# Two-layer diffusion transformer forward pass with Fourier mixing and attention

A Trainium2 kernel in Tile, and a series of changes to it. Each change is traced through the code, then its result is given.

Layer 0 mixes tokens through a DFT, then multiplies the result `fd` by a SiLU gate whose weight products are formed for 26 blocks as 13 pairs of seven half-size units. FP32 operands are split into high and low parts and `mm3` runs three TensorE matmuls per product into PSUM tiles of one bank each. Weights arrive through `raw` (three slots) and `load` on `nc.sync`, are split into tag `ws`, and intermediate tiles live in tags `act` (34 slots), `t` (32) and `y`. The generator `ada_jobs` interleaves the modulation dot products (`gt0`, `gs1`, `sh1`) with the units and with the two output-projection sweeps. Data dependencies and slot waits are tracked automatically, while `issue_after` adds pure issue-order edges.

## The inputs

The reference program's inputs, by name, type and shape:

~~~text
x: float32 [1, 256, 2048]
c: float32 [1, 2048]
ctx: float32 [1, 256, 2048]
c_ctx: float32 [2048]
norm_g: float32 [2, 2048]
ada_w: float32 [2, 2048, 6144]
ada_b: float32 [2, 6144]
w_out: float32 [2, 4096, 2048]
fnet_w_in: float32 [1, 2048, 8192]
fnet_w_mix: float32 [1, 16, 256, 256]
attn_w_in: float32 [1, 2048, 9216]
attn_sink: float32 [1, 64]
gmlp_w_in: float32 [0, 2048, 12288]
gmlp_w_s: float32 [0, 16, 128, 128]
gmlp_b_s: float32 [0, 16, 128]
gmlp_ln_g: float32 [0, 4096]
gmlp_ln_b: float32 [0, 4096]
final_g: float32 [2048]
~~~

## The kernel

This version passes the check below. Parts that the changes do not touch are left out, as marked.

~~~python
from contextlib import ExitStack, contextmanager, nullcontext
import numpy as np
import concourse.bass as bass
import concourse.tile as tile
from concourse import mybir
from concourse._compat import with_exitstack
from concourse.masks import make_identity
F32 = mybir.dt.float32
F32R = mybir.dt.float32r
AF = mybir.ActivationFunctionType
ALU = mybir.AluOpType
AX = mybir.AxisListType
P = 128
D = 2048
KT = D // P
DB = 4096
NB = DB // P
N = 256
G = 16
GD = 256
EPS = 1e-6
@with_exitstack
def tile_dit(ctx: ExitStack, tc: tile.TileContext, a: dict, out: bass.AP):
    nc = tc.nc
    V, S, PE, GP = nc.vector, nc.scalar, nc.tensor, nc.gpsimd
    const = ctx.enter_context(tc.tile_pool(name="const", bufs=1))
    rawp = ctx.enter_context(tc.tile_pool(name="raw", bufs=3))
    wsp = ctx.enter_context(tc.tile_pool(name="ws", bufs=6))
    actp = ctx.enter_context(tc.tile_pool(name="act", bufs=34))
    pp = ctx.enter_context(tc.tile_pool(name="ps", bufs=8, space=bass.MemoryType.PSUM))
    dram = ctx.enter_context(tc.tile_pool(name="dram", bufs=1, space=bass.MemoryType.DRAM))
    def psum():
        return pp.tile([P, 512], F32, tag="ps", name="ps")
    def raw(src, q=None):
        t = rawp.tile([P, D], F32, tag="raw", name="raw")
        n = src.shape[-1]
        with tc.issue_after(last_dma[0]) if inorder[0] else nullcontext():
            last_dma[0] = (q or nc.sync).dma_start(t[:, :n], src).ins
        return t
    inorder = [False]
    last_dma = [None]
    def act(dt=F32):
        return actp.tile([P, 512], dt, tag="act", name="act")
    def cload(name, shape, q=None, pool=const):
        t = pool.tile(shape, F32, tag=name, name=name)
        (q or nc.gpsimd).dma_start(t, a[name])
        return t
    def split(h, l, src):
        S.copy(h, src)
        V.tensor_tensor(l, src, h.bitcast(F32), op=ALU.subtract)
    def half_split(t, i):
        h = wsp.tile([P, 1024], F32R, tag="ws", name="wh")
        l = wsp.tile([P, 1024], F32R, tag="ws", name="wl")
        split(h, l, t[:, i * 1024 : (i + 1) * 1024])
        return h, l
    def ws_split(t):
        return [half_split(t, i) for i in range(2)]
    def mm3(o, wh, wl, xh, xl, start, stop):
        PE.matmul(o, wh, xh, start=start, stop=False)
        PE.matmul(o, wh, xl, start=False, stop=False)
        return PE.matmul(o, wl, xh, start=False, stop=stop).ins
    def rsqrt(pool, src, w, tag):
        v = pool.tile([P, w], F32, tag=tag + "v", name=tag + "v")
        t = pool.tile([P, w], F32, tag=tag + "s", name=tag + "s")
        r = pool.tile([P, w], F32, tag=tag + "r", name=tag + "r")
        V.tensor_scalar(v, src, 1.0 / D, EPS, op0=ALU.mult, op1=ALU.add)
        GP.tensor_tensor(r, v, mhalf[:, 0:w], op=ALU.pow)
        V.tensor_tensor(t, r, r, op=ALU.mult)
        V.scalar_tensor_tensor(t, t, -0.5, v, op0=ALU.mult, op1=ALU.mult)
        V.scalar_tensor_tensor(r, t, 1.5, r, op0=ALU.add, op1=ALU.mult)
        return r
    ident = const.tile([P, P], F32, name="ident")
    make_identity(nc, ident)
    ones = const.tile([P, 1], F32, name="ones")
    GP.memset(ones, 1.0)
    mhalf = const.tile([P, 4], F32, name="mhalf")
    GP.memset(mhalf, -0.5)
    def bcast_rows(r4, dst):
        o = psum()
        for t in range(4):
            PE.matmul(o[:, t * P : (t + 1) * P], r4[:, t : t + 1].broadcast_to([P, P]), ident, start=True, stop=True)
        S.copy(dst, o)
    gs0 = const.tile([P, KT, 2], F32, name="gs0")
    sh0 = const.tile([P, KT, 2], F32, name="sh0")
    gt0 = const.tile([P, KT, 2], F32, name="gt0")
    gs1 = const.tile([P, KT, 2], F32, name="gs1")
    sh1 = const.tile([P, KT, 2], F32, name="sh1")
    gt1 = const.tile([P, KT, 1], F32, name="gt1")
# ... lines 89 to 92 left out
    c32 = const.tile([P, KT, 32], F32, name="c32")
# ... lines 94 to 96 left out
    def load_uh(g, kh, ld=raw, *until):
        return ld(a["wu"][g, kh], *until)[:, : 8 * 2 * 127].rearrange("p (k s c) -> p k s c", k=8, s=2)
    def fold_uh(v, g, kh):
        m = wsp.tile([P, 8, 127], F32, tag="ws", name="wm")
        fold_end[0] = V.tensor_tensor(m, v[:, :, 0, :], v[:, :, 1, :], op=ALU.subtract).ins
        if g < 2:
            t = wsp.tile([P, 8, 127], F32, tag="ws", name="wp")
# ... lines 104 to 111 left out
    def split_uh(v, m):
        fl = {}
        for nm, t in (("m", m), ("p", v)):
            l = wfp.tile([P, 8, 127], F32R, tag="wf", name=f"w{nm}l")
            h = wfp.tile([P, 8, 127], F32R, tag="wf", name=f"w{nm}h")
            split(h, l, t)
            fl[nm] = (h, l)
        return fl
    def load_u(g):
        return [split_uh(*f) for f in [fold_uh(load_uh(g, kh), g, kh) for kh in range(2)]]
    lay0 = ctx.enter_context(ExitStack())
    adap = lay0.enter_context(tc.tile_pool(name="ada", bufs=1))
    r_bc = adap.tile([P, 512], F32, name="r_bc")
    dsh = adap.tile([P, 2, KT // 2], F32, name="dsh")
# ... lines 126 to 129 left out
    sx = sta.enter_context(tc.tile_pool(name="sx", reuse_waits="tile", bufs=1))
    with tc.tile_pool(name="st", reuse_waits="tile", bufs=1, side="right") as st:
        xn = [sx.tile([P, D], F32, name=f"xn{t}") for t in range(4)]
        for t in range(4):
            nc.sync.dma_start(xn[t], a["x2"][t * P : (t + 1) * P, :])
        ss = st.tile([P, 4], F32, name="ss")
        rr = st.tile([P, 4], F32, name="rr")
        f0 = st.tile([P, KT, 2], F32, name="f0")
        sh16 = st.tile([P, KT, 2], F32, name="sh16")
        dump = st.tile([P, D], F32, tag="raw2", name="dump", bufs=2)
        sxd = std.enter_context(tc.tile_pool(name="sxd", reuse_waits="tile", bufs=1, side="right"))
        dm = sxd.tile([P, 2, N], F32, name="dm")
        nc.scalar.dma_start(dm, a["dmat"])
        dh = sxd.tile([P, 4, N], F32R, name="dh")
        dl = sxd.tile([P, 4, N], F32R, name="dl")
# ... lines 145 to 151 left out
        def raw_st(src, until):
            slot = min(ring, key=lambda r: r[1])
            slot[1] = until
            if slot[0] == "raw":
                return raw(src)
            t = (st if slot[0] == "raw2" else sxd).tile([P, D], F32, tag=slot[0], name=slot[0], bufs=2)
            nc.sync.dma_start(t[:, : src.shape[-1]], src)
            return t
        pe_end = [None]
        @contextmanager
        def pe_next():
            with tc.issue_after(pe_end[0]) if pe_end[0] else nullcontext():
                yield
# ... lines 165 to 167 left out
        def ada_tile(i):
            nb, which, kg = i // 8, 1 - i // 4 % 2, i % 4
            t = raw_st(a["awp"][which, nb, kg], i / 2)
            if kg == 0:
                oa[0] = psum()
            for j in range(4):
                with pe_next():
                    r = PE.matmul(oa[0][j * 32 : (j + 1) * 32, :], c32[:, kg * 4 + j, :], t[:, j * 512 : (j + 1) * 512], start=kg == 0, stop=kg == 3)
            pe_end[0] = r.ins
        def ada_rows():
            rows = st.tile([P, 512], F32, tag="rows", name="rows")
            rows_end[0] = S.copy(rows, oa[0]).ins
            return rows
        def ada_fin(nb, which, rows):
            o2 = psum()
            with pe_next():
                for j in range(4):
                    r = PE.transpose(o2[:, j * P : (j + 1) * P], rows[:, j * P : (j + 1) * P], ident)
            pe_end[0] = r.ins
            kq = slice(nb * 4, nb * 4 + 4)
            dst = (sh0, gs0)[which][:, kq, :]
            V.tensor_reduce(dst, o2.rearrange("p (a j s) -> p a s j", a=4, j=4)[:, :, 0:2, :], axis=AX.X, op=ALU.add)
            V.tensor_tensor(dst, dst, adab[:, 0, which, kq], op=ALU.add)
            if which:
                V.scalar_tensor_tensor(dst, dst, 1.0, ng[:, 0, kq], op0=ALU.add, op1=ALU.mult)
        def fix_f0(nb):
            kq = slice(nb * 4, nb * 4 + 4)
            V.tensor_scalar(sh16[:, kq], sh0[:, kq], 16.0, None, op0=ALU.mult)
            V.tensor_tensor(f0[:, kq], f0[:, kq], gs0[:, kq], op=ALU.mult)
            V.tensor_tensor(f0[:, kq], f0[:, kq], sh16[:, kq], op=ALU.add)
            for k in range(nb * 4, nb * 4 + 4):
                h, l = hx[k]
                V.tensor_copy(h[:, :, 0], f0[:, k, :])
                f0_end[0] = V.tensor_tensor(l[:, :, 0], f0[:, k, :], h[:, :, 0].bitcast(F32), op=ALU.subtract).ins
        xs, od = {}, {}
        def x_split(nb):
            for s in range(2):
                hl = [wsp.tile([P, 1024], F32R, tag="ws", name=n_) for n_ in ("xh", "xl")]
# ... lines 206 to 214 left out
        def dft_unit(k, ss_=(0, 1)):
            nb, j = k // 4, k % 4
            if k not in od:
                od[k] = psum()
            q = slice(j * P, (j + 1) * P)
            for s, tt in [(s, tt) for s in ss_ for tt in range(2)]:
                t = s * 2 + tt
                h, l = xs[nb, t]
                with pe_next():
                    r = mm3(od[k][:, s * N : (s + 1) * N], h[:, q], l[:, q], dh[:, t, :], dl[:, t, :], tt == 0, tt == 1)
            pe_end[0] = r
        def evac_dft(k):
            o = od.pop(k)
            r = act()
            S.copy(r, o)
            V.tensor_copy(f0[:, k, :], o[:, 0::N])
            hx.append(r)
        scale_end = [None]
        def scale_hx(k):
            r = hx[k]
            h, l = act(F32R), act(F32R)
            for s in range(2):
                q = slice(s * N, (s + 1) * N)
                S.activation(h[:, q], r[:, q], AF.Copy, scale=gs0[:, k, s : s + 1])
                scale_end[0] = V.scalar_tensor_tensor(l[:, q], r[:, q], gs0[:, k, s : s + 1], h[:, q].bitcast(F32), op0=ALU.mult, op1=ALU.subtract).ins
            hx[k] = (h.rearrange("p (s j) -> p s j", s=2), l.rearrange("p (s j) -> p s j", s=2))
# ... lines 241 to 283 left out
        wfp = us.enter_context(tc.tile_pool(name="wfp", reuse_waits="tile", bufs=8))
# ... lines 285 to 295 left out
        ua = us.enter_context(tc.tile_pool(name="ua", reuse_waits="tile", bufs=2))
        def load_m(g):
            m = ua.tile([P, 2, GD], F32, tag="m", name="m", bufs=1)
            nc.scalar.dma_start(m, a["wm"][g])
            mt = wsp.tile([P, 2, GD], F32, tag="ws", name="mt")
            lr = ua.tile([P, 2, GD], F32R, tag="ml", name="ml")
            mh = ua.tile([P, 2, GD], F32R, tag="mh", name="mh")
# ... lines 303 to 313 left out
            pqh = ua.tile([P, 512], F32R, tag="pqh", name="pqh")
            pql = ua.tile([P, 512], F32R, tag="pql", name="pql")
            split(pqh, pql, o)
            sp = ua.tile([96, GD], F32R, tag="sp", name="sp")
# ... lines 318 to 322 left out
        def u_step(g, nm, k):
            c0, c1 = dict(m=(128, 256), p=(0, 130))[nm]
            if k == 0:
                ou[g][nm] = psum()[0:127, 0 : 2 * (c1 - c0)].rearrange("p (s j) -> p s j", s=2)
            wh, wl = wu[g][k // 8][nm]
            h, l = hx[k]
            return mm3(ou[g][nm], wh[:, k % 8, :], wl[:, k % 8, :], h[:, :, c0:c1], l[:, :, c0:c1], k == 0, k == KT - 1)
        def sp_step(k):
            if k == 0:
                ou[0]["s"] = psum()[0:32, 0:260].rearrange("p (s j) -> p s j", s=2)
            h, l = hx[k]
            q = slice(k * 32, (k + 1) * 32)
            return mm3(ou[0]["s"], sph[:, q], spl[:, q], h[:, :, 0:130], l[:, :, 0:130], k == 0, k == KT - 1)
# ... lines 336 to 341 left out
        def fill_pe(n):
            for _ in range(n):
                g, nm, k = fill.pop(0)
                with pe_next():
                    r = sp_step(k) if nm == "s" else u_step(g, nm, k)
            pe_end[0] = r
        for p in range(8, 16):
            if p == 8:
                cst = ua.tile([P, 4, P], F32, name="cst", bufs=1)
                nc.scalar.dma_start(cst, a["cst"])
                ch = ua.tile([P, 4, P], F32R, name="ch", bufs=1)
                cl = ua.tile([P, 4, P], F32R, name="cl", bufs=1)
                mk = cload("mk", [96, G], nc.scalar, adap)
                wsr = wsp.tile([P, 512], F32, tag="ws", name="wsr")
                nc.scalar.dma_start(wsr, a["wsp"])
            opening_step(p)
            if p == 9:
# ... lines 359 to 361 left out
                spw = wsp.tile([P, 1024], F32R, tag="ws", name="spw")
# ... lines 363 to 381 left out
    fd = [dram.tile([P, 512], F32, name=f"fd{b}") for b in range(NB)]
    up = us.enter_context(tc.tile_pool(name="up", reuse_waits="tile", bufs=2))
    ft_end = [None, None]
    asp = up.tile([96, 2, 130], F32R, name="asp", bufs=1)
    for g in range(G):
# ... lines 387 to 391 left out
        if g == 0:
            am = []
            for i in range(2):
                mh = up.tile([P, 2, P], F32R, name=f"mh{i}", bufs=1)
                ml = up.tile([P, 2, P], F32R, name=f"ml{i}", bufs=1)
# ... lines 397 to 399 left out
        if g == 1:
            with tc.issue_after(f0_end[0]):
                pqh, pql, sp = load_m(g)
        elif g > 2:
            pqh, pql, sp = load_m(g)
        oa = {} if g > 1 else ou[g]
        def part(xs, ks=range(KT)):
            for nm, c0, c1 in xs:
                if nm not in oa:
                    oa[nm] = psum()[0:127, 0 : 2 * (c1 - c0)].rearrange("p (s j) -> p s j", s=2)
            for k in ks:
                for nm, c0, c1 in xs:
                    wh, wl = w[k // 8][nm]
                    h, l = hx[k]
                    r = mm3(oa[nm], wh[:, k % 8, :], wl[:, k % 8, :], h[:, :, c0:c1], l[:, :, c0:c1], k == 0, k == KT - 1)
            return r
        if 1 < g < G - 1:
            m_end = part(parts[:1])
            if g == 2:
                with tc.issue_after(f0_end[0]), tc.issue_after(m_end):
                    pqh, pql, sp = load_m(g)
        elif g == G - 1:
            mix()
            part(parts)
        if g == 0:
            ov = ou[0]["s"]
            S.copy(asp[0:32], ov)
            S.copy(asp[64:96], ov)
            pqh, pql, sp = m0
            asp_end = V.tensor_tensor(asp[32:64], ov, asp[0:32].bitcast(F32), op=ALU.subtract).ins
        mh, ml = am[g % 2]
        split(mh[0:127, :, 1:128], ml[0:127, :, 1:128], oa["m"][:, :, 1:128])
        if 0 < g < G - 1:
            mix()
        if 1 < g < G - 1:
            part(parts[1:])
        ph = up.tile([127, 2, 130], F32R, tag="aph", name="aph")
        pl = up.tile([127, 2, 130], F32R, tag="apl", name="apl")
        split(ph, pl, oa["p"])
        def mix(g=g, mh=mh, ml=ml, ph=ph, pl=pl, pqh=pqh, pql=pql, sp=sp):
            for db in range(2):
                q = slice(db * P, (db + 1) * P)
                q2 = slice(GD + db * P, GD + (db + 1) * P)
                gs_ = psum()
                gv = gs_[:, 0:256].rearrange("p (s j) -> p s j", s=2)
                mm3(gv, pqh[0:127, q2], pql[0:127, q2], mh[0:127], ml[0:127], True, True)
                gc = psum()
                gcv = gc[:, 0:260].rearrange("p (s j) -> p s j", s=2)
                PE.matmul(gcv, sp[:, q], asp, start=True, stop=False)
                mm3(gcv, pqh[0:127, q], pql[0:127, q], ph, pl, False, True)
                gsb = up.tile([P, 2, P], F32, tag="gsb", name="gsb")
                S.copy(gsb, gv)
                ft = up.tile([P, 2, N], F32, tag="ft", name="ft")
                V.tensor_tensor(ft[:, :, 0:128], gcv[:, :, 0:128], gsb, op=ALU.subtract)
                ft_end[0] = V.tensor_tensor(ft[:, :, 129:256], gcv[:, :, 1:128], gsb[:, :, 1:128], op=ALU.add).ins
                if g == G - 3:
                    ft_end[1] = ft_end[0]
                S.copy(ft[:, :, 128:129], gcv[:, :, 128:129])
                (nc.gpsimd if g < G - 1 else nc.scalar).dma_start(fd[g * 2 + db], ft.rearrange("p s j -> p (s j)"))
        if g == G - 1:
            mix()
    us.close()
    def ada_done(i):
        layer, which, dst = ((0, 2, gt0), (1, 1, gs1), (1, 0, sh1))[i]
        V.tensor_tensor(acc[:, i, 0:2], acc[:, i, 0:2], acc[:, i, 2:4], op=ALU.add)
        V.tensor_tensor(dst, acc[:, i, 0], acc[:, i, 1], op=ALU.add)
        V.tensor_tensor(dst, dst, adab[:, layer, which], op=ALU.add)
        if (layer, which) == (1, 1):
            V.scalar_tensor_tensor(dst, dst, 1.0, ng[:, 1], op0=ALU.add, op1=ALU.mult)
    wide = [None]
    def dot(o, x, y, dst):
        V.tensor_tensor_reduce(o, x, y, 1.0, 0.0, ALU.mult, ALU.add, dst)
    def ada_jobs():
        for pieces in ((0,), (1, 2)):
            for kh in range(2):
                cb = adap.tile([P, 2, 1024], F32, tag="cb", name="cb")
                with tc.issue_after(hs_end[2]):
                    nc.gpsimd.dma_start(cb, a["crow"][:, kh].broadcast_to([P, 2, 1024]))
                with tc.issue_after(hs_end[1]):
                    S.activation(cb, cb, AF.Silu)
                for i in pieces:
                    for fg in range(8):
# ... lines 482 to 488 left out
                        else:
                            for j in range(4):
                                f, kq = j // 2, j % 2
                                w = act()
                                load(w, src[:, j * 512 : (j + 1) * 512])
                                for s in range(2):
                                    dot(w if s else junk, w, cb[:, s, kq * 512 : kq * 512 + 512], acc[:, i, kh * 2 + kq, fg * 2 + f, s : s + 1])
                                if j < 3:
                                    yield
                        if kh == 1 and fg == 7:
                            ada_done(i)
                        yield
        while True:
            yield
    ada = ada_jobs()
    adat = lay0.enter_context(tc.tile_pool(name="adat", bufs=1))
    junk = adat.tile([P, 512], F32, name="junk")
    acc = adat.tile([P, 3, 4, KT, 2], F32, name="acc")
    GP.memset(acc, 0.0)
    yd = [dram.tile([P, 512], F32, name=f"yd{b}") for b in range(NB)]
    K2 = KT // 2
    with tc.tile_pool(name="tk", reuse_waits="tile", bufs=32) as tk, tc.tile_pool(name="rx", reuse_waits="tile", bufs=2) as rx:
        def tmp(dt=F32):
            return tk.tile([P, 512], dt, tag="t", name="t")
        def load(t, src):
            with tc.issue_after(last_dma[0]):
                last_dma[0] = nc.sync.dma_start(t, src).ins
        hs, rt, tt = {}, {}, {}
        hs_end = [None] * 3
        def make_hs(k):
            xt = act() if k in (0, K2) else tmp()
            hs_end[2] = nc.gpsimd.dma_start(xt, a["xT"][:, k, :]).ins
            h, l = act(F32R), act(F32R)
            for s in range(2):
                q = slice(s * N, (s + 1) * N)
                t = xt[:, q]
                with tc.issue_after(ft_end[1]):
                    V.scalar_tensor_tensor(t, t, gs0[:, k, s : s + 1], r_bc[:, q], op0=ALU.mult, op1=ALU.mult)
                hs_end[1] = S.activation(h[:, q], t, AF.Identity, bias=sh0[:, k, s : s + 1]).ins
                hs_end[0] = V.scalar_tensor_tensor(l[:, q], t, sh0[:, k, s : s + 1], h[:, q].bitcast(F32), op0=ALU.add, op1=ALU.subtract).ins
            hs[k], rt[k] = (h, l), xt
        def make_t(k):
            x, y = rt[k], rt.pop(k + K2)
            x0, x1_, y0, y1_ = x[:, 0:N], x[:, N : 2 * N], y[:, 0:N], y[:, N : 2 * N]
            V.scalar_tensor_tensor(x0, x0, dsh[:, 0, k : k + 1], x1_, op0=ALU.add, op1=ALU.subtract)
            V.scalar_tensor_tensor(x1_, y1_, dsh[:, 1, k : k + 1], x1_, op0=ALU.add, op1=ALU.subtract)
            V.scalar_tensor_tensor(y1_, y1_, sh0[:, k + K2, 1:2], x0, op0=ALU.add, op1=ALU.add)
            V.scalar_tensor_tensor(y0, y0, sh0[:, k + K2, 0:1], y1_, op0=ALU.add, op1=ALU.subtract)
            t1 = tmp(F32R)
            split(t1[:, 0:N], t1[:, N : 2 * N], x0)
            h, l = tmp(F32R), tmp(F32R)
            S.activation(h, y, AF.Copy, scale=-1.0)
            V.scalar_tensor_tensor(l, y, -1.0, h.bitcast(F32), op0=ALU.mult, op1=ALU.subtract)
            tt[k] = ((t1[:, 0:N], t1[:, N : 2 * N]), (h[:, N : 2 * N], l[:, N : 2 * N]), (h[:, 0:N], l[:, 0:N]))
        def make_t3(k):
            h, l = hs[k]
            split(h[:, N : 2 * N], l[:, N : 2 * N], rt.pop(k)[:, N : 2 * N])
        def y_load(b):
            y = tmp()
            load(y, fd[b])
            return y
        def y_store(b, y, z):
            V.tensor_tensor(y, y, z, op=ALU.mult)
            nc.gpsimd.dma_start(yd[b], y)
        def z_out(b, o):
            y, z = y_load(b), tmp()
            S.activation(z, o, AF.Silu)
            y_store(b, y, z)
        inorder[0] = True
        o4 = [psum() for _ in range(4)]
        for kp in range(K2):
            if kp % 4 == 0:
                wr = [raw(a["wz0"][kp // 4 + 2 * i]) for i in range(2)]
            w2 = []
            for i in range(2):
                make_hs(kp + K2 * i)
                if kp % 2 == 0:
                    with tc.issue_after(hs_end[0]) if kp else nullcontext(), tc.issue_after(hs_end[1]) if kp else nullcontext():
                        w2.append(half_split(wr[i], kp % 4 // 2))
            if kp % 2 == 0:
                w = w2
            for i in range(2):
                wh, wl = w[i]
                for b in range(4):
                    q = slice((kp % 2) * 512 + b * P, (kp % 2) * 512 + (b + 1) * P)
                    mm3(o4[b], wh[:, q], wl[:, q], *hs[kp + K2 * i], kp + i == 0, kp * 2 + i == KT - 1)
            if kp in (4, 6):
                with tc.issue_after(hs_end[0]), tc.issue_after(hs_end[1]):
                    make_t(kp // 2 - 2)
        nt = 2
        for b in range(4, NB - 2 * 13):
            w = ws_split(raw(a["wz"][b - 4]))
            if b == 4:
                for c in range(4):
                    z_out(c, o4[c])
            for _ in range(3):
                if nt < K2:
                    with tc.issue_after(hs_end[0]), tc.issue_after(hs_end[1]):
                        make_t(nt)
                    nt += 1
            o = psum()
            for k in range(KT):
                wh, wl = w[k // 8]
                q = slice((k % 8) * P, (k % 8 + 1) * P)
                zend = mm3(o, wh[:, q], wl[:, q], *hs[k], k == 0, k == KT - 1)
            z_out(b, o)
        for k in range(K2):
            make_t3(k)
        seq = []
        for p in range(13):
            for nm, t in (("5", 0), ("1", 1), ("2", 3), ("6", 5), ("7", 9), ("3", 11), ("4", 13)):
                if p == 0:
                    t = {"1": -2, "2": -1}.get(nm, t)
                if p == 13 - 1:
                    t = {"2": 10, "4": 11, "3": 12}.get(nm, t)
                seq.append((7 * p + t, p, nm))
        seq.sort()
        first = {}
        for n, (_, p, nm) in enumerate(seq):
            first.setdefault(p, n)
        pr, ready = {}, {}
        def wz(b, kh):
            return a["wz"][b - 4][:, kh * 1024 : (kh + 1) * 1024]
        def load_pair(p):
            b = NB - 2 * 13 + 2 * p
            rq = rawp.tile([P, D], F32, tag="raw", name="raw")
            r, q = rq[:, 0:1024], rq[:, 1024:2048]
            load(r, wz(b + 1, 0))
            load(q, wz(b, 0))
            nc.gpsimd.dma_start(out=r, in_=wz(b + 1, 1), accum_op=ALU.add)
            pr[p] = dict(b=b, r=r, q=q)
        def load_rx(p, nm):
            t = rx.tile([P, 1024], F32, tag="rx", name="rx")
            d = pr[p]
            load(t, wz(d["b"] + (nm == "4"), 1))
            d[nm] = t
        def prep(n):
            _, p, nm = seq[n]
            d = pr[p]
            src = d[{"5": "r", "6": "r", "3": "r", "1": "q", "7": "q"}.get(nm, nm)]
            ready[n] = half_split(src, 0)
            if nm in "561":
                nc.gpsimd.dma_start(out=src, in_=wz(d["b"] + (nm == "1"), int(nm == "6")), accum_op=ALU.add)
        tok = {
            "1": lambda k: [t[:, 0:N] for t in hs[k]],
            "2": lambda k: [t[:, 0:N] for t in hs[k + K2]],
            "3": lambda k: [t[:, N : 2 * N] for t in hs[k + K2]],
            "4": lambda k: tt[k][2],
            "5": lambda k: tt[k][0],
# ... lines 638 to 640 left out
        def unit(n):
            _, p, nm = seq[n]
            d = pr[p]
            wh, wl = ready.pop(n)
            o = psum()[:, 0:N]
            with tc.issue_after(zend[0]):
                for k in range(K2):
                    q = slice(k * P, (k + 1) * P)
                    r = mm3(o, wh[:, q], wl[:, q], *tok[nm](k), k == 0, k == K2 - 1)
            zend[0] = r
            lo, hi = slice(0, N), slice(N, 2 * N)
            if nm == "1":
                d["zb"] = tmp()
            elif nm == "7":
                d["zc"] = tmp()
            zb, zc = d.get("zb"), d.get("zc")
            def add(dst, x, y):
                V.tensor_tensor(dst, x, y, op=ALU.add)
            if nm == "5":
                d["n5"] = o
            elif nm == "1":
                S.copy(zb[:, lo], o)
            elif nm == "2":
                d["n2"] = o
            elif nm == "6":
                add(zb[:, hi], o, zb[:, lo])
            if nm in "26":
                d["v"] = d.get("v", 0) + 1
            if nm in "26" and d["v"] == 2:
                add(zb[:, lo], d["n2"], zb[:, lo])
            if nm == "7":
                add(zc[:, lo], o, zb[:, hi])
                add(zc[:, hi], d["n5"], zc[:, lo])
                add(zb[:, hi], d["n5"], zb[:, hi])
                S.activation(zc[:, hi], zc[:, hi], AF.Silu, scale=-1.0)
            elif nm == "3":
                add(zb[:, hi], o, zb[:, hi])
                S.activation(zb, zb, AF.Silu)
                y_store(d["b"], d["yb"], zb)
            elif nm == "4":
                add(zc[:, lo], o, zc[:, lo])
                S.activation(zc[:, lo], zc[:, lo], AF.Silu, scale=-1.0)
                y_store(d["b"] + 1, d["yc"], zc)
        zend = [zend]
        for n in range(-8, len(seq)):
# ... lines 686 to 688 left out
            m = n + 5
            if 0 <= m < len(seq) and seq[m][2] in "24":
                load_rx(*seq[m][1:])
            m = n + 4
            if 0 <= m < len(seq) and seq[m][2] in "34":
                d = pr[seq[m][1]]
                d["y" + "bc"[seq[m][2] == "4"]] = y_load(d["b"] + (seq[m][2] == "4"))
            if 0 <= n + 2 < len(seq):
                prep(n + 2)
            if n >= 0:
                unit(n)
                if seq[n][2] in "5673" and seq[n][1] < 10:
                    next(ada)
        ys = {}
        def y_in(i, new):
            for j in range(2):
                b = i * 2 + j
                ys[b] = new()
                load(ys[b], yd[b])
        for i in range(2):
            y_in(i, tmp)
    x1, sqs = [], []
    yy = {}
    with tc.tile_pool(name="yl", reuse_waits="tile", bufs=32) as yl:
        wide[0] = yl.tile([P, 1024], F32, name="junkw", bufs=1)
        def y_new():
            return yl.tile([P, 512], F32, tag="y", name="y")
        yhl = [dram.tile([2, P, 512], F32R, name=f"yhl{b}") for b in range(NB)]
        def y_back(i):
            for j in range(2):
                t = [yl.tile([P, 512], F32R, tag="y", name="yr") for _ in range(2)]
                for q in range(2):
                    nc.gpsimd.dma_start(t[q], yhl[i % 16 * 2 + j][q])
                yy[i, j] = t
        def y_split0(i):
            for j in range(2):
                h, l = act(F32R), act(F32R)
                split(h, l, ys[i * 2 + j])
                yy[i, j] = (h, l)
                for q in range(2):
                    nc.gpsimd.dma_start(yhl[i * 2 + j][q], (h, l)[q])
        def evac0(k, o):
            t = xin.pop(0)
            for s in range(2):
                q = slice(s * N, (s + 1) * N)
                V.scalar_tensor_tensor(t[:, q], o[:, q], gt0[:, k, s : s + 1], t[:, q], op0=ALU.mult, op1=ALU.add)
            x1.append(t)
            t2 = act()
            S.activation(t2, t, AF.Square)
            if 0 < k < 15:
                V.tensor_tensor(sqs[0], sqs[0], t2, op=ALU.add)
            else:
                sqs.append(t2)
        xin = []
        ada_rate = {5: 2, 10: 2, 15: 0, 16: 0, 30: 0, 31: 0, **{i: 2 for i in (17, 19, 20, 22, 24, 25, 27, 28)}}
        y_split0(0)
        for i in range(2, 4):
            y_in(i, y_new)
        for i in range(32):
            sw, kg = i // 16, i % 16
            if kg == 0:
                o = [psum() for _ in range(8)]
            w = ws_split(raw(a["wo0"][sw, kg]))
            if i < 15:
                y_split0(i + 1)
            if i < 12:
                y_in(i + 4, y_new)
            if 13 <= i < 29:
                y_back(i + 3)
            if kg >= 12:
                for k in range(sw * 8 + (kg - 12) * 2, sw * 8 + (kg - 12) * 2 + 2):
                    t = act()
                    nc.gpsimd.dma_start(t, a["xT"][:, k, :])
                    xin.append(t)
            for _ in range(ada_rate.get(i, 1)):
                next(ada)
            edge = kg in (0, 15)
            for j, b in [(j, b) for b in range(8) for j in range(2)] if edge else [(j, b) for j in range(2) for b in range(8)]:
                q = slice(b * P, (b + 1) * P)
                mm3(o[b], w[j][0][:, q], w[j][1][:, q], *yy[i, j], kg + j == 0, kg * 2 + j == NB - 1)
                if kg == 15 and j == 1:
                    evac0(sw * 8 + b, o[b])
    inorder[0] = False
    x1d = dram.tile([2, P, D], F32, name="x1d")
    gated = dram.tile([1, D], F32, name="gated")
    def x1_turn(tb, c):
        o = psum()
        for j in range(4):
            PE.transpose(o[:, j * P : (j + 1) * P], x1[c * 4 + j][:, tb * P : (tb + 1) * P], ident)
        t = act()
        S.copy(t, o)
        nc.scalar.dma_start(x1d[tb, :, c * 512 : (c + 1) * 512], t)
    for c in range(3):
        for tb in range(2):
            x1_turn(tb, c)
    r_bc1 = act()
    o = psum()
    for t in range(4):
        for i in range(2):
# ... lines 788 to 793 left out
    l1c = ctx.enter_context(tc.tile_pool(name="l1c", reuse_waits="tile", bufs=1))
# ... lines 795 to 797 left out
    nsink = l1c.tile([P, 64], F32, name="nsink")
    V.tensor_scalar(nsink, sink, -1.0, None, op0=ALU.mult)
    def roped(dst, src, tb, pool, tag="rt", eng=V):
        t2 = pool.tile([P, 512], F32, tag=tag, name="rt")
        sv = src.rearrange("p (h d) -> p h d", d=64)
        eng.tensor_tensor(dst.rearrange("p (h d) -> p h d", d=64), sv, rope[:, 0, tb, :].unsqueeze(1).broadcast_to([P, 8, 64]), op=ALU.mult)
        s4 = src.rearrange("p (h a t i) -> p h a t i", a=2, t=2, i=16)
        t4 = t2.rearrange("p (h a t i) -> p h a t i", a=2, t=2, i=16)
        sn = rope[:, 1, tb, :].rearrange("p (a t i) -> p a t i", a=2, t=2)
        for t in range(2):
            eng.tensor_tensor(t4[:, :, :, t, :], s4[:, :, :, 1 - t, :], sn[:, :, t, :].unsqueeze(1).broadcast_to([P, 8, 2, 16]), op=ALU.mult)
        eng.tensor_tensor(dst, dst, t2, op=ALU.add)
    with tc.tile_pool(name="h1", reuse_waits="tile", bufs=16) as h1p:
        hx1 = []
        v2 = [[None] * 2 for _ in range(4)]
        kT = []
        with tc.tile_pool(name="kvp", reuse_waits="tile", bufs=2) as kvp:
            gacc = kvp.tile([P, 2, KT], F32, name="gacc", bufs=1)
            ccb = []
            def gate_job(i):
                kh, fg = i // 8, i % 8
                if fg == 0:
                    cb = kvp.tile([P, 1024], F32, tag="cb", name="cb", bufs=1)
                    nc.gpsimd.dma_start(cb, a["crow"][:, kh, 0, :].broadcast_to([P, 1024]))
                    S.activation(cb, cb, AF.Silu)
                    ccb.append(cb)
                w = raw(a["adw"][3, kh, fg])
                for f in range(2):
                    wf = w[:, f * 1024 : (f + 1) * 1024]
                    dot(wf, wf, ccb[kh], gacc[:, kh, fg * 2 + f : fg * 2 + f + 1])
            hc1 = []
            for k in range(KT):
                hx = h1p.tile([P, 512], F32R, tag="h1", name="h1")
                hc = kvp.tile([P, 512], F32R, tag="h1c", name="h1c", bufs=16)
                t = kvp.tile([P, 512], F32, tag="ht", name="ht")
# ... lines 833 to 838 left out
                hc1.append(hc)
            o = [[psum() for _ in range(2)] for _ in range(4)]
            for kg in range(8):
                w = ws_split(raw(a["wkv"][kg]))
                for i in range(2):
                    gate_job(kg * 2 + i)
                for j in range(2):
                    k = kg * 2 + j
                    wh, wl = w[j]
                    for tb in range(4):
                        h = (hx1, hc1)[tb // 2][k]
                        c = (tb % 2) * P
                        for kv in range(2):
                            q = slice(kv * 512, (kv + 1) * 512)
                            mm3(o[tb][kv], h[:, c : c + P], h[:, N + c : N + c + P], wh[:, q], wl[:, q], k == 0, k == KT - 1)
            g1 = gt1.rearrange("p k s -> p (k s)")
            V.tensor_tensor(g1, gacc[:, 0], gacc[:, 1], op=ALU.add)
# ... lines 856 to 879 left out
            gr = const.tile([KT, P], F32, name="gr")
# ... lines 881 to 885 left out
        with tc.tile_pool(name="at", reuse_waits="tile", bufs=2) as at:
            kk, qq, obs, szs = {}, {}, {}, {}
            defer = []
            def w1_next():
                n = kg1[0]
                kg1[0] += 1
                if n % 2 == 0:
                    raw1[0] = raw(a["wo1a"][n // 2])
                return half_split(raw1[0], n % 2)
            def y_split(k):
                if 16 <= k < 20:
                    t = act(F32R)
                else:
                    t = (h1p if k < 16 else fin[0]).tile([P, 512], F32R, tag="h1" if k < 16 else "ys", name="ys", bufs=16)
                split(t[:, 0:N], t[:, N : 2 * N], y1[k // 2][:, (k % 2) * N : (k % 2 + 1) * N])
                yh.append(t)
            def o1_step(k, os_, wh, wl):
                while len(yh) <= min(k + 2, NB - 1) and (len(yh) < 20 or fin):
                    y_split(len(yh))
                for tb in range(2):
                    mm3(os_[tb], yh[k][:, tb * P : (tb + 1) * P], yh[k][:, N + tb * P : N + (tb + 1) * P], wh, wl, k == 0, k == NB - 1)
            slot = [0]
            def prep_kk(hk):
                kkh = at.tile([P, 512], F32R, tag="kkh", name="kkh")
                kkl = at.tile([P, 512], F32R, tag="kkl", name="kkl")
                b = (hk % 2) * 64
                src = kT[hk // 2][b : b + 64, :]
                for c in (0, 64):
                    S.copy(kkh[c : c + 64, :], src)
                for c in (0, 64):
                    GP.tensor_tensor(kkl[c : c + 64, :], src, kkh[b : b + 64, :].bitcast(F32), op=ALU.subtract)
                kk[hk] = (kkh, kkl)
# ... lines 918 to 931 left out
            def q_turn(hk, p2, qr):
# ... lines 933 to 937 left out
                qa = at.tile([P, 512], F32R, tag="qa", name="qa", bufs=4)
                qb = at.tile([P, 512], F32R, tag="qb", name="qb", bufs=4)
# ... lines 940 to 965 left out
            def prep(u):
                kind, n, i, _ = u
                if kind == "o":
                    if i == 1:
                        return None
                    return w1_next()
                src = (kind, n, i // 2)
                if src not in raws1:
                    raws1[src] = raw(a["wq"][n, i // 2] if kind == "q" else a["wz1"][n])
                return half_split(raws1[src], i % 2)
            ready = {}
            def emit_unit():
# ... lines 978 to 1005 left out
                else:
# ... lines 1007 to 1015 left out
                    if i == 1:
                        th = at.tile([P, N], F32, tag="th", name="th", bufs=3)
                        zs = at.tile([P, N], F32, tag="zs", name="zs", bufs=1)
# ... lines 1019 to 1025 left out
            def emit_y(blk):
                if blk not in szs or (blk, 1) not in obs or blk in ydone:
                    return
                ydone.add(blk)
                if blk % 2 == 0:
                    y1.append(act())
                V.scalar_tensor_tensor(y1[blk // 2][:, (blk % 2) * N : (blk % 2 + 1) * N], obs[blk, 1], 0.5, szs.pop(blk), op0=ALU.mult, op1=ALU.mult)
            def stage_s(i):
# ... lines 1034 to 1037 left out
                pt = at.tile([P, 2, 512], F32, tag="p", name="p")
                mx = at.tile([P, 2], F32, tag="mx", name="mx")
                sm = at.tile([P, 2], F32, tag="sm", name="sm")
                es = at.tile([P, 2], F32, tag="es", name="es")
# ... lines 1042 to 1057 left out
            def stage_t(pt):
                res = []
                for kp in range(2):
# ... lines 1061 to 1065 left out
                    ph = at.tile([P, 512], F32R, tag="ph", name="ph")
                    pl = at.tile([P, 512], F32R, tag="pl", name="pl")
# ... lines 1068 to 1070 left out
            def stage_o(i, pts):
# ... lines 1072 to 1079 left out
                if hh == 0:
                    obs[blk, 0] = at.tile([P, N], F32, tag="ob", name="ob", bufs=4)
                ob = obs[blk, 0]
                t = at.tile([64, N], F32, tag="ot", name="ot", bufs=1)
# ... lines 1084 to 1093 left out
            def filler():
                j = slot[0]
                slot[0] += 1
                emit_unit()
                if defer and defer[0][0] + 2 < j:
                    defer.pop(0)[1]()
# ... lines 1100 to 1112 left out
        with tc.tile_pool(name="fin", reuse_waits="tile", bufs=1) as fp:
            fin.append(fp)
            gbc = fp.tile([P, D], F32, name="gbc")
# ... lines 1116 to 1121 left out
            fg = fp.tile([P, D], F32, name="fg")
            nc.gpsimd.dma_start(fg, a["fg"].broadcast_to([P, D]))
            ss = fp.tile([P, 9], F32, name="ss")
            def evac(tb, cb, o, c0=0, c1=512, col=None):
                col = tb * 4 + cb if col is None else col
                q, qx = slice(cb * 512 + c0, cb * 512 + c1), slice(c0, c1)
                t, x = act()[:, 0 : c1 - c0], x2[tb][cb][:, qx]
                V.tensor_tensor(t, o[:, qx], gbc[:, q], op=ALU.mult)
                V.tensor_tensor(x, x, t, op=ALU.add)
                S.activation(t, x, AF.Square, accum_out=ss[:, col : col + 1])
                if cb < 3:
                    GP.tensor_tensor(x, x, fg[:, q], op=ALU.mult)
# ... lines 1134 to 1152 left out
            o = [psum() for _ in range(2)]
            def step(k, tb, wh, wl, q=slice(0, 512)):
                mm3(o[tb][:, q], yh[k][:, tb * P : (tb + 1) * P], yh[k][:, N + tb * P : N + (tb + 1) * P], wh[:, q], wl[:, q], k == 0, k == NB - 1)
            def finish(tb):
                s2 = fp.tile([P, 1], F32, tag="s2", name="s2", bufs=2)
# ... lines 1158 to 1196 left out
def _perm():
    j = np.arange(N)
    return np.where(j <= 128, j, 384 - j)
# ... lines 1200 to 1273 left out
_OUT = (N, D)
def kernel(**inputs):
    import concourse.bacc as bacc
    from concourse.bass_utils import run_bass_kernel_spmd
    inputs = {k: np.asarray(v) for k, v in inputs.items()}
    arrays = _layout(inputs)
    nc = bacc.Bacc("TRN2", target_bir_lowering=False, num_devices=1)
    aps = {k: nc.dram_tensor(f"in_{k}", v.shape, F32, kind="ExternalInput").ap() for k, v in arrays.items()}
    out = nc.dram_tensor("out_0", _OUT, F32, kind="ExternalOutput").ap()
    with tile.TileContext(nc, schedule_with_timeline_sim=True) as tc:
        tile_dit(tc, aps, out)
    r = run_bass_kernel_spmd(nc, [{f"in_{k}": v for k, v in arrays.items()}], core_ids=[0])
    return r.results[0]["out_0"][np.argsort(_perm())][None]
~~~

## The check

Each version is built for the chip and then run in the instruction-level simulator with its race detector on. The run must end, and the outputs must be finite and agree with the reference within bounds. A version can fail by a data race (a PSUM bank conflict among them), a semaphore race, a deadlock, NaN or inf, wrong values, a read of memory that it has not written, or a refusal by the build. The simulator fills memory that was never written with NaN and refuses most reads of bytes that still belong to an earlier tile. Tile gives a tile its slot at its first write; tiles of one tag take their slots in the order in which the code first writes them, while other ready work may be reordered; a deadlock over slots is found when the kernel is built.

## Change 1, to the kernel above

~~~diff
--- before.py
+++ after.py
@@ -554,7 +554,6 @@
             y, z = y_load(b), tmp()
             S.activation(z, o, AF.Silu)
             y_store(b, y, z)
-        inorder[0] = True
         o4 = [psum() for _ in range(4)]
         for kp in range(K2):
             if kp % 4 == 0:
@@ -573,8 +572,7 @@
                     q = slice((kp % 2) * 512 + b * P, (kp % 2) * 512 + (b + 1) * P)
                     mm3(o4[b], wh[:, q], wl[:, q], *hs[kp + K2 * i], kp + i == 0, kp * 2 + i == KT - 1)
             if kp in (4, 6):
-                with tc.issue_after(hs_end[0]), tc.issue_after(hs_end[1]):
-                    make_t(kp // 2 - 2)
+                make_t(kp // 2 - 2)
         nt = 2
         for b in range(4, NB - 2 * 13):
             w = ws_split(raw(a["wz"][b - 4]))
~~~

The change drops `inorder[0] = True`, so `raw` loads no longer issue behind `last_dma[0]`, and calls `make_t(kp // 2 - 2)` without its two `issue_after` guards. Two things are to be checked: whether the `raw` loads and the `load` calls on `nc.sync` keep an order in which every awaited slot is freed, and whether `make_t` updates the `xt` tiles only after `make_hs` has read them.

`raw` still stores its transfer in `last_dma[0]`, and `load` still runs under `tc.issue_after(last_dma[0])`. Every `load` stays behind the transfer traced before it; only the edge from a `raw` back to its predecessor is gone. A `raw` that moves forward occupies a `raw` slot and none of `t`, `act` or `rx`. Each tag is granted in code order, with `rq` of `load_pair` included in `raw`, so neither it nor a `load` traced behind it takes a slot from an earlier tile. In this loop `wr` holds two of three slots, last read by `half_split` at `kp` 2 and 6, before the next `raw` is traced. Every awaited slot is still freed.

`make_t` runs with `k` 0 at `kp` 4 and `k` 1 at `kp` 6. `make_hs` read `rt[0]`, `rt[8]`, `rt[1]` and `rt[9]` at `kp` 0 and 1. The in-place writes carry write-after-read dependencies on those reads, which need no issue edge. At `kp` 6 tag `t` holds 12 `xt` tiles and six results, 18 of 32.

Verdict: it passes the check.

Result: the version passed the check.

## Change 2, on top of change 1

~~~diff
--- before.py
+++ after.py
@@ -493,8 +493,6 @@
                                 load(w, src[:, j * 512 : (j + 1) * 512])
                                 for s in range(2):
                                     dot(w if s else junk, w, cb[:, s, kq * 512 : kq * 512 + 512], acc[:, i, kh * 2 + kq, fg * 2 + f, s : s + 1])
-                                if j < 3:
-                                    yield
                         if kh == 1 and fg == 7:
                             ada_done(i)
                         yield
@@ -554,6 +552,7 @@
             y, z = y_load(b), tmp()
             S.activation(z, o, AF.Silu)
             y_store(b, y, z)
+        inorder[0] = True
         o4 = [psum() for _ in range(4)]
         for kp in range(K2):
             if kp % 4 == 0:
@@ -581,8 +580,7 @@
                     z_out(c, o4[c])
             for _ in range(3):
                 if nt < K2:
-                    with tc.issue_after(hs_end[0]), tc.issue_after(hs_end[1]):
-                        make_t(nt)
+                    make_t(nt)
                     nt += 1
             o = psum()
             for k in range(KT):
@@ -695,7 +693,7 @@
                 prep(n + 2)
             if n >= 0:
                 unit(n)
-                if seq[n][2] in "5673" and seq[n][1] < 10:
+                if seq[n][2] in "6":
                     next(ada)
         ys = {}
         def y_in(i, new):
@@ -721,10 +719,8 @@
         def y_split0(i):
             for j in range(2):
                 h, l = act(F32R), act(F32R)
-                split(h, l, ys[i * 2 + j])
+                split(h, l, ys[i % 16 * 2 + j])
                 yy[i, j] = (h, l)
-                for q in range(2):
-                    nc.gpsimd.dma_start(yhl[i * 2 + j][q], (h, l)[q])
         def evac0(k, o):
             t = xin.pop(0)
             for s in range(2):
@@ -738,7 +734,7 @@
             else:
                 sqs.append(t2)
         xin = []
-        ada_rate = {5: 2, 10: 2, 15: 0, 16: 0, 30: 0, 31: 0, **{i: 2 for i in (17, 19, 20, 22, 24, 25, 27, 28)}}
+        ada_rate = {2: 2, 5: 2, 8: 2, 11: 2, 15: 0, 16: 0, 19: 2, 22: 2, 25: 2, 28: 2, 30: 0, 31: 0}
         y_split0(0)
         for i in range(2, 4):
             y_in(i, y_new)
@@ -747,12 +743,10 @@
             if kg == 0:
                 o = [psum() for _ in range(8)]
             w = ws_split(raw(a["wo0"][sw, kg]))
-            if i < 15:
+            if i < 31:
                 y_split0(i + 1)
-            if i < 12:
-                y_in(i + 4, y_new)
-            if 13 <= i < 29:
-                y_back(i + 3)
+            if i < 14:
+                y_in((i + 4) % 16, y_new)
             if kg >= 12:
                 for k in range(sw * 8 + (kg - 12) * 2, sw * 8 + (kg - 12) * 2 + 2):
                     t = act()
~~~

The change coarsens and reschedules `ada_jobs`, removes the guards from `make_t(nt)`, puts `inorder[0] = True` back, and replaces the `yhl` round trip with a second split of `ys`. Two things are to be checked: whether `gt0`, `gs1` and `sh1` are complete before they are read, and whether the tag `y` slots hold every `ys` tile that `y_split0` reads in both sweeps.

`ada_jobs` has 3 pieces × 2 `kh` × 8 `fg`, 48 steps. Unit "6" occurs once per pair, giving 13 calls, and each now emits all four `j`. `ada_rate` gives 28 indices at least one call and eight of them a second, 36 more, so 49 calls cover 48 steps. `gt0` needs 16 steps, reached at `i` 2, and `evac0` first reads it at `i` 15. Step 48 falls at `i` 28, which completes `gs1` and `sh1` before layer 1.

`y_in` fills four tag `y` tiles before the sweep and 28 in it, exactly the 32 slots, so none is recycled. At `i` 12 and 13 the index `(i + 4) % 16` reloads `ys[0]` to `ys[3]`; `y_split0(16)` and `y_split0(17)` read them at `i` 15 and 16. The `tk` copies end with `y_split0(1)` at `i` 0. Splits run to index 31, so each `yy[i, j]` exists. In the second sweep tag `act` holds at most eight split tiles, 16 `x1` and `xin` tiles and two squares, 26 of 34.

`make_t(nt)` peaks at 32 of 32 `t` slots, and its in-place writes wait for the `make_hs` reads by data dependency.

Verdict: it passes the check.

Result: the version passed the check.

## Change 3, on top of change 2

~~~diff
--- before.py
+++ after.py
@@ -638,44 +638,36 @@
             _, p, nm = seq[n]
             d = pr[p]
             wh, wl = ready.pop(n)
-            o = psum()[:, 0:N]
+            bank = {"5": "z", "3": "z", "2": "y"}.get(nm, "x")
+            if nm in "152":
+                d[bank] = psum()[:, 0:N]
+            o = d[bank]
             with tc.issue_after(zend[0]):
                 for k in range(K2):
                     q = slice(k * P, (k + 1) * P)
-                    r = mm3(o, wh[:, q], wl[:, q], *tok[nm](k), k == 0, k == K2 - 1)
+                    r = mm3(o, wh[:, q], wl[:, q], *tok[nm](k), k == 0 and nm in "152", k == K2 - 1)
             zend[0] = r
+            if nm in "15":
+                d["zb" if nm == "1" else "zc"] = tmp()
+            zb, zc = d.get("zb"), d.get("zc")
             lo, hi = slice(0, N), slice(N, 2 * N)
             if nm == "1":
-                d["zb"] = tmp()
+                S.copy(zb[:, lo], o)
+            elif nm == "5":
+                S.copy(zc[:, hi], o)
+            elif nm == "2":
+                V.tensor_tensor(zb[:, lo], o, zb[:, lo], op=ALU.add)
+            elif nm == "6":
+                S.copy(zb[:, hi], o)
             elif nm == "7":
-                d["zc"] = tmp()
-            zb, zc = d.get("zb"), d.get("zc")
-            def add(dst, x, y):
-                V.tensor_tensor(dst, x, y, op=ALU.add)
-            if nm == "5":
-                d["n5"] = o
-            elif nm == "1":
-                S.copy(zb[:, lo], o)
-            elif nm == "2":
-                d["n2"] = o
-            elif nm == "6":
-                add(zb[:, hi], o, zb[:, lo])
-            if nm in "26":
-                d["v"] = d.get("v", 0) + 1
-            if nm in "26" and d["v"] == 2:
-                add(zb[:, lo], d["n2"], zb[:, lo])
-            if nm == "7":
-                add(zc[:, lo], o, zb[:, hi])
-                add(zc[:, hi], d["n5"], zc[:, lo])
-                add(zb[:, hi], d["n5"], zb[:, hi])
+                V.tensor_tensor(zc[:, hi], o, zc[:, hi], op=ALU.add)
                 S.activation(zc[:, hi], zc[:, hi], AF.Silu, scale=-1.0)
             elif nm == "3":
-                add(zb[:, hi], o, zb[:, hi])
+                V.tensor_tensor(zb[:, hi], o, zb[:, hi], op=ALU.add)
                 S.activation(zb, zb, AF.Silu)
                 y_store(d["b"], d["yb"], zb)
-            elif nm == "4":
-                add(zc[:, lo], o, zc[:, lo])
-                S.activation(zc[:, lo], zc[:, lo], AF.Silu, scale=-1.0)
+            else:
+                S.activation(zc[:, lo], o, AF.Silu, scale=-1.0)
                 y_store(d["b"] + 1, d["yc"], zc)
         zend = [zend]
         for n in range(-8, len(seq)):
@@ -705,17 +697,10 @@
             y_in(i, tmp)
     x1, sqs = [], []
     yy = {}
-    with tc.tile_pool(name="yl", reuse_waits="tile", bufs=32) as yl:
+    with tc.tile_pool(name="yl", reuse_waits="tile", bufs=28) as yl:
         wide[0] = yl.tile([P, 1024], F32, name="junkw", bufs=1)
         def y_new():
             return yl.tile([P, 512], F32, tag="y", name="y")
-        yhl = [dram.tile([2, P, 512], F32R, name=f"yhl{b}") for b in range(NB)]
-        def y_back(i):
-            for j in range(2):
-                t = [yl.tile([P, 512], F32R, tag="y", name="yr") for _ in range(2)]
-                for q in range(2):
-                    nc.gpsimd.dma_start(t[q], yhl[i % 16 * 2 + j][q])
-                yy[i, j] = t
         def y_split0(i):
             for j in range(2):
                 h, l = act(F32R), act(F32R)
@@ -745,8 +730,8 @@
             w = ws_split(raw(a["wo0"][sw, kg]))
             if i < 31:
                 y_split0(i + 1)
-            if i < 14:
-                y_in((i + 4) % 16, y_new)
+            if i < 12:
+                y_in(i + 4, y_new)
             if kg >= 12:
                 for k in range(sw * 8 + (kg - 12) * 2, sw * 8 + (kg - 12) * 2 + 2):
                     t = act()
~~~

The change lets several units accumulate in shared PSUM tiles `x`, `y` and `z`, rewrites the combining steps, cuts `yl` to 28 slots, and ends the reload of the first `ys` tiles. Two things are to be checked: whether each read of `d[bank]` sees exactly the products its output needs, and whether `ys[0]` to `ys[3]`, allocated from `tk`, remain readable for the second sweep without blocking `yl` slots.

Unit "1" starts bank `x`, and "6", "7", "4" add to it, at offsets 1 (-2 in the first pair), 5, 9 and 13 (11 in the last pair). Bank `z` takes "5" then "3"; `y` takes "2". On the chip, the reads see 1, 1+6, 1+6+7 and 1+6+7+4 on `x` and 5 and 5+3 on `z`, which give the sums the replaced adds formed. At most five of eight PSUM slots are live.

`tk` spans 32 × 2 = 64 KiB per partition. `yl` opens where `tk` closed and needs 4 KiB for `junkw` plus 28 × 2, 60 KiB, so at least two of `ys[0]` to `ys[3]` lie under it. They are now last read by `y_split0(16)` and `y_split0(17)`.

A first write there, by `junkw` or a `y_in` load, waits for those reads. A stopped load halts the `last_dma` chain; a stopped `junkw` halts the dots, whose pieces then keep their slots, so that later transfers of the chain wait. The dots keep the single `cb` slot, and the next `cb` transfer waits on it. `y_split0(16)` follows `y_split0(15)` in tag `act`, which needs the stopped chain: a circle.

Verdict: it deadlocks.

Result: the version deadlocked.

~~~text
DeadlockException: Deadlock detected!
Tile cb_8179 (needed by I-8180, InstDMACopy from kernel.py::477) is waiting for a slot of tag 'cb' (without tag= or offset=, a tile's tag is its name) of pool 'ada' (bufs=1); all of that tag's slots are held by cb_6844.
If the tiles on a line above must be live at the same time, raise bufs= for their tag or give some of them another tag.
  line 1260, in kernel: with tile.TileContext(nc, schedule_with_timeline_sim=True) as tc:
~~~

## Change 4, on top of change 2

~~~diff
--- before.py
+++ after.py
@@ -552,7 +552,6 @@
             y, z = y_load(b), tmp()
             S.activation(z, o, AF.Silu)
             y_store(b, y, z)
-        inorder[0] = True
         o4 = [psum() for _ in range(4)]
         for kp in range(K2):
             if kp % 4 == 0:
@@ -709,13 +708,6 @@
         wide[0] = yl.tile([P, 1024], F32, name="junkw", bufs=1)
         def y_new():
             return yl.tile([P, 512], F32, tag="y", name="y")
-        yhl = [dram.tile([2, P, 512], F32R, name=f"yhl{b}") for b in range(NB)]
-        def y_back(i):
-            for j in range(2):
-                t = [yl.tile([P, 512], F32R, tag="y", name="yr") for _ in range(2)]
-                for q in range(2):
-                    nc.gpsimd.dma_start(t[q], yhl[i % 16 * 2 + j][q])
-                yy[i, j] = t
         def y_split0(i):
             for j in range(2):
                 h, l = act(F32R), act(F32R)
~~~

The change drops `inorder[0] = True`, so `raw` loads lose their `issue_after(last_dma[0])`, and deletes `yhl` and `y_back`. Two things are to be checked: whether `raw` loads that may be reordered against `load` calls on `nc.sync` still leave every slot wait satisfiable, and whether no remaining code reads `yhl` or calls `y_back`.

Without `inorder[0]`, `raw` uses `nullcontext()` but still records itself in `last_dma[0]`; `load` keeps its `issue_after`. With tag `raw` granted in code order, a `load` therefore never passes an earlier `raw`, while a `raw`, and a `load` traced behind it, can pass earlier loads. Such a `raw` reads only an input array and takes only a `raw` slot, and such a `load` takes its slot in the code order of its tag. That tag has three slots granted in code order, shared with `rq`, whose first write is a `load`, so a later `raw` cannot be served before an earlier `rq`. The other earlier loads wait on `t`, `rx`, `act` or `y` slots, none of which a `raw` holds. The splits that follow an early `raw` draw on the six `ws` slots, also in code order, so an earlier split keeps its claim. No wait can come to depend on a later transfer.

The only writer of `yhl` was `y_split0` before its store loop went, and the sweep calls `y_split0(i + 1)` for `i < 31` and `y_in` for `i < 14`, with no `y_back`. Both sweeps take `yy[i, j]` from `act` tiles split from `ys[i % 16 * 2 + j]`. Nothing reads the deleted names.

Verdict: it passes the check.

Result: the version passed the check.

## Change 5, to the kernel above

~~~diff
--- before.py
+++ after.py
@@ -583,8 +583,7 @@
                     z_out(c, o4[c])
             for _ in range(3):
                 if nt < K2:
-                    with tc.issue_after(hs_end[0]), tc.issue_after(hs_end[1]):
-                        make_t(nt)
+                    make_t(nt)
                     nt += 1
             o = psum()
             for k in range(KT):
@@ -642,7 +641,10 @@
             _, p, nm = seq[n]
             d = pr[p]
             wh, wl = ready.pop(n)
-            o = psum()[:, 0:N]
+            bank = {"5": "z", "3": "z", "2": "y"}.get(nm, "x")
+            if nm in "152":
+                d[bank] = psum()[:, 0:N]
+            o = d[bank]
             with tc.issue_after(zend[0]):
                 for k in range(K2):
                     q = slice(k * P, (k + 1) * P)
~~~

The change removes the guards from `make_t(nt)` and makes units of a pair reuse PSUM tiles `x`, `y` and `z`, each unit still starting at `k == 0`. Two things are to be checked: whether every result in `d[bank]`, `n5` and `n2` included, is consumed before the next unit restarts that tile, and whether `make_t` gets its tag `t` slots without holding up work that frees them.

Bank `x` serves units "1", "6", "7" and "4" at offsets 1, 5, 9 and 13; the last pair has "4" at 11 and the first has "1" at -2, the same order. Each unit's copy or add out of `x` is traced inside that unit, before the next one restarts it. `n5` stays in `z` until unit "7" at offset 9 reads it twice; "3" restarts `z` at 11, or 12 in the last pair. `n2` sits in `y`, which only "2" writes. The restarts wait for these reads as write-after-read on one tile. Each tile is a whole bank, so the bits cleared at `k == 0` (the Trainium skill's PSUM page) belong to no other bank. Two pairs keep at most five of eight slots.

After the `kp` loop tag `t` holds 13 `xt` tiles and six results, 19. Each `make_t(nt)` adds three and frees `rt[nt + 8]`, so `make_t(7)` needs 29 + 3, exactly 32. The `z_out` tiles before it are freed by `y_store`, which needs no `t` tile of `make_t`.

Verdict: it passes the check.

Result: the version passed the check.

## Change 6, on top of change 2

~~~diff
--- before.py
+++ after.py
@@ -616,7 +616,7 @@
         def load_rx(p, nm):
             t = rx.tile([P, 1024], F32, tag="rx", name="rx")
             d = pr[p]
-            load(t, wz(d["b"] + (nm == "4"), 1))
+            nc.sync.dma_start(t, wz(d["b"] + (nm == "4"), 1))
             d[nm] = t
         def prep(n):
             _, p, nm = seq[n]
@@ -638,7 +638,10 @@
             _, p, nm = seq[n]
             d = pr[p]
             wh, wl = ready.pop(n)
-            o = psum()[:, 0:N]
+            bank = {"5": "z", "3": "z", "2": "y"}.get(nm, "x")
+            if nm in "152":
+                d[bank] = psum()[:, 0:N]
+            o = d[bank]
             with tc.issue_after(zend[0]):
                 for k in range(K2):
                     q = slice(k * P, (k + 1) * P)
@@ -709,13 +712,6 @@
         wide[0] = yl.tile([P, 1024], F32, name="junkw", bufs=1)
         def y_new():
             return yl.tile([P, 512], F32, tag="y", name="y")
-        yhl = [dram.tile([2, P, 512], F32R, name=f"yhl{b}") for b in range(NB)]
-        def y_back(i):
-            for j in range(2):
-                t = [yl.tile([P, 512], F32R, tag="y", name="yr") for _ in range(2)]
-                for q in range(2):
-                    nc.gpsimd.dma_start(t[q], yhl[i % 16 * 2 + j][q])
-                yy[i, j] = t
         def y_split0(i):
             for j in range(2):
                 h, l = act(F32R), act(F32R)
~~~

The change issues the `load_rx` transfer directly on `nc.sync` outside the `last_dma` chain, shares PSUM tiles among a pair's units, and deletes `yhl` and `y_back`. Two things are to be checked: whether the `rx` load can take any place in the `nc.sync` queue without a circular slot wait, and whether each value in `d[bank]` is read before a later unit's `k == 0` matmul overwrites it.

The `rx` tiles are requested by `load_rx` five units ahead and read by `half_split` in `prep` two units ahead. The tag has two slots granted in code order, so a load waits only for the split of the tile two before it. That split needs one of three `ws` pairs, freed by matmuls of units traced earlier, and none of those needs a later `rx` tile. The transfer reads only the input `wz` and no longer touches `last_dma`, so the `load` chain neither waits for it nor loses an edge between its own members. Wherever the transfer lands, its slot wait ends.

On `x` the units run "1", "6", "7", "4", and each one's copy or add out of `o` is traced in that unit, before the next `k == 0` matmul. `n5` in `z` is read in unit "7" at offset 9, ahead of "3" at 11 or 12. `n2` in `y` is never overwritten. Write-after-read dependencies on the shared tile enforce this order. Overlapping pairs hold five of eight PSUM slots, and nothing calls the deleted `y_back`.

Verdict: it passes the check.

Result: the version passed the check.

## Change 7, to the kernel above

~~~diff
--- before.py
+++ after.py
@@ -493,8 +493,6 @@
                                 load(w, src[:, j * 512 : (j + 1) * 512])
                                 for s in range(2):
                                     dot(w if s else junk, w, cb[:, s, kq * 512 : kq * 512 + 512], acc[:, i, kh * 2 + kq, fg * 2 + f, s : s + 1])
-                                if j < 3:
-                                    yield
                         if kh == 1 and fg == 7:
                             ada_done(i)
                         yield
~~~

The change removes the `yield` between the four `j` pieces in `ada_jobs`, so one `next(ada)` emits all four loads and their dots. Two things are to be checked: whether four successive `act()` tiles can be granted slots while `hs` holds its own, without stalling the `last_dma` chain for good, and whether `cb` and `acc` stay correct as the pieces complete at earlier calls.

During the units `hs` keeps 32 of the 34 `act` slots, and the other two come free when `make_t(0)` and `make_t3(0)` finish with `rt[8]` and `rt[0]`. Each `w` is read by two dots, the first writing `junk` and the second writing `w` itself, and is then free. The third `load` of a call waits for the first tile's dots. Those need `w`, `cb`, `junk` and `acc`, and no later `nc.sync` transfer, so the `last_dma` chain pauses there and resumes. The units read nothing from `ada_jobs`.

`nm in "5673"` with pairs below 10 gives 40 calls, now 40 of the 48 steps; the sweeps supply the remaining eight by `i` 6, and further calls meet `while True`. Each dot owns one `acc` column, indexed by `i`, `kh * 2 + kq`, `fg * 2 + f` and `s`. `ada_done(i)` follows the dots of the step with `kh == 1 and fg == 7`. The single `cb` slot is refilled only after the dots on the old tile, so an early finish only moves the sums forward.

Verdict: it passes the check.

Result: the version passed the check.
